# A change to a kernel

A Trainium2 kernel in raw Bass. Each change is traced through the code before it is run; then its result is given, and at the end why.

## The inputs

From the reference program:

~~~python
D_MODEL = 1024
BATCH = 1
SEQ = 256
DEPTH = 1
DEC_BATCH = 1
DEC_SEQ = 256
PAST_LEN = 128
PLE_DIM = 256
EPS = 1e-6
CONV_K = 4
SSD_HEADS = 16
SSD_HEAD_DIM = 64
SSD_INNER = SSD_HEADS * SSD_HEAD_DIM
SSD_GROUPS = 4
SSD_STATE = 128
SSD_XBC = SSD_INNER + 2 * SSD_GROUPS * SSD_STATE
SSD_CHUNK = 128
GDN_HEADS = 8
GDN_HEAD_DIM = 128
GDN_INNER = GDN_HEADS * GDN_HEAD_DIM
GDN_CHUNK = 64
PEER_HEADS = 8
PEER_KEYS = 128
PEER_EXPERTS = PEER_KEYS * PEER_KEYS
PEER_QDIM = 256
PEER_TOPK = 16
PEER_BLOCK = 128
IN_SIZES = (SSD_INNER, SSD_XBC, 2 * SSD_HEADS, 3 * GDN_INNER, GDN_INNER, 2 * GDN_HEADS, 2 * GDN_HEADS, D_MODEL, D_MODEL)
IN_COLS = sum(IN_SIZES)
IN_SPLITS = tuple(int(s) for s in np.cumsum(IN_SIZES)[:-1])
kernel_name = 'hybrid_bissd_bigdn_peer_encoder'
~~~

The reference program's inputs, by name, type and shape:

~~~text
x_prompt: float32 [1, 256, 1024]
x_sample: float32 [1, 256, 1024]
p_prompt: float32 [1, 1, 256, 256]
p_sample: float32 [1, 1, 256, 256]
norm_mix: float32 [1, 1024]
w_in: float32 [1, 1024, 9280]
ssd_conv_w: float32 [1, 4, 2048]
ssd_conv_b: float32 [1, 2048]
ssd_a_log: float32 [1, 2, 16]
ssd_dt_bias: float32 [1, 2, 16]
ssd_d: float32 [1, 16]
ssd_norm: float32 [1, 1024]
w_ssd_out: float32 [1, 1024, 1024]
gdn_conv_w: float32 [1, 4, 3072]
gdn_a_log: float32 [1, 2, 8]
gdn_dt_bias: float32 [1, 2, 8]
gdn_norm: float32 [1, 128]
w_gdn_out: float32 [1, 1024, 1024]
w_out: float32 [1, 1024, 1024]
norm_ffn: float32 [1, 1024]
peer_query: float32 [1, 1024, 2048]
peer_keys: float32 [1, 8, 2, 128, 128]
expert_u: float32 [1, 16384, 1024]
expert_v: float32 [1, 16384, 1024]
norm_ple: float32 [1, 1024]
w_ple_gate: float32 [1, 1024, 1024]
w_ple_proj: float32 [1, 256, 1024]
norm_final: float32 [1024]
~~~

## The kernel

This version passes the check below. Parts that the changes do not touch are left out, as marked.

~~~python
import collections
import numpy as np
import concourse.bass as bass
from concourse import mybir
from concourse.alu_op_type import AluOpType as ALU
ACT = mybir.ActivationFunctionType
AX = mybir.AxisListType
F32 = mybir.dt.float32
F32R = mybir.dt.float32r
U32 = mybir.dt.uint32
P = 128
SEQS = 2
L = 256
T = SEQS * L
TT = T // P
TS = L // P
# ... lines 17 to 20 left out
SSD_H, SSD_P, SSD_G, SSD_N = 16, 64, 4, 128
SSD_R = SSD_H // SSD_G
GDN_H, GDN_D = 8, 128
PEER_H, PEER_K, TOPK = 8, 128, 16
NHZ = 2 * PEER_H
HK = PEER_H * TOPK
CW = 512
N_CONV = (SSD_H * SSD_P + 2 * SSD_G * SSD_N + 3 * GDN_H * GDN_D) // P
NEG = -3.0e38
DENSE = 3
# ... lines 31 to 38 left out
COL_SSDN = COL_PLE + KT
COL_GDNN = COL_SSDN + KT
COLS = COL_GDNN + 1
ROW_BIAS = 0
# ... lines 43 to 54 left out
class Steps:
    def __init__(self, eng, sem):
        self.eng, self.sem, self.base, self.k, self.i, self.per = eng, sem, 0, 0, None, 0
    def loop(self, i, per):
        self.i, self.per, self.base, self.k = i, per, self.base + self.k, 0
    def end(self, trips):
        assert self.k == self.per, (self.k, self.per)
        self.base, self.k, self.i = self.base + trips * self.per, 0, None
    def value(self):
        return self.base + self.k if self.i is None else self.i * self.per + (self.base + self.k)
    def done(self, ins):
        self.k += 1
        ins.then_inc(self.sem, 1)
        self.eng.wait_ge(self.sem, self.value())
def hold(eng, m, sem, value):
    eng.wait_ge(sem, value)
    eng.sem_inc(m.held[eng.engine], 1)
class Region:
    def __init__(self, nc, start, end):
        self.nc, self.at, self.end = nc, start, end
    def take(self, name, shape, dt=F32):
        size = 4 * int(np.prod(shape[1:]))
        size += -size % 32
        assert self.at + size <= self.end, (name, self.at + size - self.end)
        t = self.nc.alloc_sbuf_tensor_at(f"{name}_sb", shape, dt, offset=self.at)
        self.at += size
        return t
# ... lines 82 to 86 left out
AT_XT, AT_OG, AT_CH, AT_WORK, AT_END = 57.25, 73.25, 89.25, 169.25, 222.5
# ... lines 88 to 93 left out
def build(nc, ins, outs):
    m = M()
    m.ins, m.outs, m.sems = ins, outs, []
    base = nc.sbuf_base + -nc.sbuf_base % 64
    def sem(name):
        m.sems.append(nc.alloc_semaphore(name=name))
        return m.sems[-1]
    def region(start, end):
        return Region(nc, base + int(start * KB), base + int(end * KB))
    m.sem, m.region = sem, region
    m.held = {e.engine: nc.alloc_semaphore(name=n) for e, n in ((nc.scalar, "act_passed_a_wait"), (nc.gpsimd, "pool_passed_a_wait"), (nc.vector, "dve_passed_a_wait"))}
    r = region(0, AT_XT)
    m.sq = r.take("squares", [P, len(SQUARES), P])
# ... lines 107 to 109 left out
    h_at = r.at
    m.h = r.take("h", [P, TT, D])
    m.h_region = lambda: Region(nc, h_at, h_at + 16 * KB)
    rows_at = r.at
    m.nh = r.take("n_high", [P, KT, T], F32R)
    m.nl = r.take("n_low", [P, KT, T], F32R)
    m.rows = nc.alloc_sbuf_tensor_at("expert_rows_sb", [P, ROW_SLOTS, D], F32, offset=rows_at)
    m.stat = r.take("stat", [P, 3, TT])
# ... lines 118 to 124 stand in the diff
    expert_stages(nc, m)
    end_stage(nc, m)
def products(pe, out, stationary, moving, ready=lambda k: None):
# ... lines 128 to 132 left out
        last = pe.matmul(out, al, bh, start=False, stop=k == n - 1)
    return last
def sq(m, name):
    return m.sq[:, SQUARES.index(name), :]
def sq_pair(m, name, mid):
    n = SQUARES.index(name)
    return m.sq[:, n:n + 2, :].unsqueeze(2).broadcast_to([P, 2, mid, P])
def end_stage(nc, m):
    nc.clear_and_free_semaphores(m.sems)
    m.sems = []
# ... lines 143 to 145 left out
        self.nc, self.m, self.col = nc, m, col
        self.xs = region.take(f"{tag}_scaled", [P, TT, D])
        (self.sq_done, self.ms_done, self.root_done, self.vec, self.scaled, self.turned, self.high_done, self.out_done) = (
            m.sem(f"{tag}_{x}") for x in ("squares_done", "mean_done", "root_done", "vector_steps", "scaled_done", "turned",
                                          "high_done", "low_done"))
    def act(self, act, ready=lambda tt: None, between=lambda: None):
        m = self.m
        for tt in range(TT):
# ... lines 154 to 164 left out
        m, st = self.m, Steps(dve, self.vec)
# ... lines 166 to 169 left out
        for tt in range(TT):
# ... lines 171 to 178 left out
        for tt in range(TT):
# ... lines 180 to 184 left out
class NormTiles(NormT):
# ... lines 186 to 195 left out
        for tt in range(1, TT):
# ... lines 197 to 204 left out
    def dve(self, dve, ready=lambda: None):
        m, st = self.m, Steps(dve, self.vec)
# ... lines 207 to 215 left out
        for tt in range(1, TT):
# ... lines 217 to 220 left out
        for kt in range(KT):
            dve.wait_ge(self.high_done, kt + 1)
            dve.scalar_tensor_tensor(m.nl[:, kt, :], m.ps[:, kt, :], m.colp[:, self.col + kt:self.col + kt + 1],
                                     bits32(m.nh[:, kt, :]), ALU.mult, ALU.subtract).then_inc(self.out_done, 1)
def mixer_stages(nc, m):
    m.xt = m.region(AT_XT, AT_OG).take("ssd_tokens", [P, TT, D])
    at = lambda tile, name, dt: m.region(AT_CH + 2 * tile, AT_CH + 2 * tile + 8).take(f"first_{name}", [P, KT // 2, CW], dt)
    m.first_w, m.first_low, m.first_high = at(CH_K, "weights", F32), at(CH_K, "low", F32R), at(CH_Q, "high", F32R)
    m.og = m.region(AT_OG, AT_CH).take("gdn_tokens", [P, TT, D])
    m.ch = m.region(AT_CH, AT_WORK).take("channels", [P, N_CONV, T])
    r = m.region(AT_END - 4.25, AT_END)
    m.small = r.take("small", [P, TT, 64])
# ... lines 233 to 239 stand in the diff
        stage(nc, m)
        end_stage(nc, m)
def log1p_coeffs():
    return [1.0 / (2 * n + 1) for n in range(0, 10)]
CH_X, CH_K, CH_V, CH_Q, CH_B, CH_C = 0, 8, 16, 24, 32, 36
def project_stage(nc, m):
    m.vt = m.ch[:, CH_X:CH_X + 8, :].rearrange("p (t a) n -> p t (a n)", t=TT)
    m.kt = m.ch[:, CH_V:CH_V + 8, :].rearrange("p (t a) n -> p t (a n)", t=TT)
    norm = NormTiles(nc, m, m.region(AT_CH, AT_WORK), "mix_norm", COL_MIX)
    x_in = [m.sem(f"tokens{tt}_loaded") for tt in range(TT)]
    eye_in, col_in, const_in = m.sem("eye_loaded"), m.sem("columns_loaded"), m.sem("constants_loaded")
# ... lines 251 to 253 left out
    NH = GDN_H
# ... lines 255 to 262 left out
    small_r, w_r, split_r = m.region(AT_XT, AT_OG), m.region(AT_OG, AT_CH), m.region(AT_WORK, AT_END - 4.25)
# ... lines 264 to 267 left out
    tab = small_r.take("a_coefficients", [P, 48])
    small_t = small_r.take("small_t", [64, T])
    s2 = split_r.take("squares_of", [P, SQUARED, T])
    wh, wl = split_r.take("w_high", [P, 2, KT, CC], F32R), split_r.take("w_low", [P, 2, KT, CC], F32R)
    norms = split_r.take("norms_of", [P, T])
# ... lines 273 to 279 stand in the diff
    ws_in, small_high, small_low = m.sem("w_small_loaded"), m.sem("w_small_high"), m.sem("w_small_low")
    high, low = m.sem("w_high_done"), m.sem("w_low_done")
# ... lines 282 to 286 left out
    squared, summed, rooted, inverted, spread, scaled = (
        m.sem(x) for x in ("qk_squared", "qk_summed", "qk_rooted", "qk_inverted", "qk_spread", "qk_scaled"))
    split_h, split_l = m.sem("norms_high_done"), m.sem("norms_low_done")
    made, zeroed = m.sem("selectors_made"), m.sem("strip_zeroed")
    rows_turned, rows_copied, rows_stored = (m.sem(f"sum_rows_{x}") for x in ("turned", "copied", "stored"))
    turned, copied = m.sem("turned"), [m.sem(f"turned_copied_{x}") for x in ("act", "dve")]
# ... lines 293 to 307 left out
        half, tt = divmod(r, TT)
# ... lines 309 to 321 left out
    with nc.Block() as block:
        @block.sync
        def _(sp):
# ... lines 325 to 327 left out
            def load(c):
                sp.dma_start(w[:, c % 2, :, :], weights_of(c)).then_inc(w_in[c % 2], 16)
# ... lines 330 to 332 left out
            sp.dma_start(m.sq[:, 0, :], sq_src[:, 0, :]).then_inc(eye_in, 16)
# ... lines 334 to 341 left out
            sp.dma_start(m.rowp[:, :], m.ins["row_params"].broadcast_to([P, ROWS])).then_inc(const_in, 16)
            sp.dma_start(m.sq[:, 1:len(SQUARES), :], sq_src[:, 1:len(SQUARES), :]).then_inc(const_in, 16)
            sp.wait_ge(part_low, 2)
            load(2)
            for c in range(3, CHUNKS):
                sp.wait_ge(low, c - 2)
                load(c)
                if c == 14:
                    sp.wait_ge(rows_copied, 1)
                    sp.dma_start(m.sum_rows, sum_rows[:, :]).then_inc(rows_stored, 16)
            sp.wait_ge(rows_stored, 16)
        @block.gpsimd
        def _(pool):
            pool.memset(m.eps[:, :], EPS)
            pool.memset(strip[:, :], 0.0).then_inc(zeroed, 1)
            pool.wait_ge(zeroed, 1)
            pool.memset(strip[:, NH - 1:NH], 1.0).then_inc(made, 1)
            for h in range(2):
                ks = slice(h * HALF, (h + 1) * HALF)
                pool.wait_ge(part_high, h + 1)
                pool.tensor_tensor(wl[:, 0, ks, :], w[:, 0, ks, :], bits32(wh[:, 0, ks, :]), ALU.subtract).then_inc(part_low, 1)
            pool.wait_ge(small_high, 1)
            pool.tensor_tensor(wsl[:, :, :], ws[:, :, :], bits32(wsh[:, :, :]), ALU.subtract).then_inc(small_low, 1)
            for c in range(1, CHUNKS):
                pool.wait_ge(high, c)
                pool.tensor_tensor(wl[:, c % 2, :, :], w[:, c % 2, :, :], bits32(wh[:, c % 2, :, :]), ALU.subtract).then_inc(low, 1)
                if c == 4:
                    pool.wait_ge(eye_in, 16)
                    pool.tensor_copy(rows[:, :, :], sq(m, "eye")[:, 0:NH].unsqueeze(2).broadcast_to([P, NH, P])).then_inc(made, 1)
        @block.tensor
        def _(pe):
# ... lines 373 to 399 left out
            for t in range(N_CONV):
# ... lines 401 to 411 left out
                if k is not None:
# ... lines 413 to 418 left out
                    pe.matmul(m.ps[:, 4, :], strip[:, NH - 1 - j:NH - 1 - j + P], s2[:, k % SQUARED, :], start=j == 0,
                              stop=j == NH - 1).then_inc(summed, 1)
                if t == DECAYS_AT:
                    pe.wait_ge(const_in, 32)
                    pe.wait_ge(dve_small, 1)
                    g = m.decay[:, :, :].rearrange("p t (a n) -> p t a n", n=16)
                    for n, mask in enumerate(("le", "ge", "gt", "lt")):
                        part = g[:, :, 1:3, :] if n % 2 else g[:, :, 0:3:2, :]
                        last = pe.matmul(m.ps[:, 5, n * P:(n + 1) * P].rearrange("p (t a n) -> p t a n", a=2, n=16), sq(m, mask), part,
                                         start=True, stop=True)
                    last.then_inc(gate_out, 1)
                if t == ROWS_AT:
# ... lines 431 to 437 stand in the diff
                    base, _, half, tt = turn(g)
                    if base == CH_K:
# ... lines 440 to 444 left out
                    if g == ROWS_TURN:
                        pe.wait_ge(rows_copied, 1)
# ... lines 447 to 449 left out
                    last.then_inc(turned, 1)
            spreads(N_CONV)
        @block.scalar
        def _(act):
            def split(c):
                act.wait_ge(w_in[c % 2], 16 * (c // 2 + c % 2))
                act.activation(wh[:, c % 2, :, :], w[:, c % 2, :, :], ACT.Copy).then_inc(high, 1)
# ... lines 457 to 482 left out
            for t in range(N_CONV):
# ... lines 484 to 498 left out
                if t == 3:
                    act.wait_ge(const_in, 32)
                    act.activation(tab[:, :], m.rowp[:, ROW_ALOG:ROW_ALOG + 48], ACT.Exp).then_inc(exped, 1)
                    act.wait_ge(gate_steps, 3)
                    act.activation(tmp[:, 2, :, :], tmp[:, 1, :, :], ACT.Exp).then_inc(exped, 1)
                    act.wait_ge(small_out, 1)
                    act.activation(m.small[:, :, 48:64], m.small[:, :, 48:64], ACT.Sigmoid)
                for n in range(2):
                    if t == NORMS_AT[n]:
                        act.wait_ge(summed, (n + 1) * NH)
                        act.activation(norms[:, :], m.ps[:, 4, :], ACT.Sqrt, bias=m.eps[:, 0:1]).then_inc(rooted, 1)
                    if t == NORMS_AT[n] + 1:
                        act.wait_ge(inverted, n + 1)
                        act.activation(norms_h[:, :], norms[:, :], ACT.Copy).then_inc(split_h, 1)
                if t == DECAYS_AT + 1:
# ... lines 514 to 527 stand in the diff
        def _(dve):
            st, sm = Steps(dve, dve_s), Steps(dve, gate_steps)
            bias = m.rowp[:, ROW_BIAS:ROW_BIAS + 48].unsqueeze(1).broadcast_to([P, TT, 48])
            z, nz, e, s, q = (tmp[:, n, :, :] for n in range(5))
            def gates_first():
                dve.wait_ge(small_out, 1)
                dve.wait_ge(const_in, 32)
                sm.done(dve.tensor_tensor(z, m.small[:, :, 0:48], bias, ALU.add))
                sm.done(dve.tensor_scalar(nz, z, -1.0, None, ALU.mult))
                sm.done(dve.tensor_tensor(nz, nz, z, ALU.min))
            def gates_second():
# ... lines 539 to 545 left out
                for c in co[-2:0:-1]:
                    sm.done(dve.scalar_tensor_tensor(q, q, c, e, ALU.add, ALU.mult))
                sm.done(dve.scalar_tensor_tensor(q, q, co[0], s, ALU.add, ALU.mult))
                sm.done(dve.tensor_scalar(z, z, 0.0, None, ALU.max))
                sm.done(dve.scalar_tensor_tensor(m.small[:, :, 0:48], q, 2.0, z, ALU.mult, ALU.add))
                sm.done(dve.tensor_scalar(tab[:, :], tab[:, :], -1.0, None, ALU.mult))
                dve.tensor_tensor(m.decay[:, :, :], m.small[:, :, 0:48], tab[:, :].unsqueeze(1).broadcast_to([P, TT, 48]),
                                  ALU.mult).then_inc(dve_small, 1)
            def copies(t):
                for g in turns_behind(t):
                    if g % 2 == 1:
                        _, out, half, tt = turn(g)
                        dve.wait_ge(turned, g + 1)
# ... lines 559 to 565 left out
            for t in range(N_CONV):
# ... lines 567 to 570 left out
                for n in range(2):
# ... lines 572 to 574 left out
                    if t == NORMS_AT[n] + 2:
                        dve.wait_ge(split_h, n + 1)
                        dve.tensor_tensor(norms_l[:, :], norms[:, :], bits32(norms_h[:, :]), ALU.subtract).then_inc(split_l, 1)
                if t == DECAYS_AT + 2:
                    dve.wait_ge(act_small, 1)
                    dve.tensor_scalar(m.ned[:, :, :, :], m.edk[:, 0:2, :, :], -1.0, None, ALU.mult)
                    for c in range(TS):
                        w = m.reach[:, c:TT:TS, :]
# ... lines 583 to 591 stand in the diff
                        scale(n)
                y = m.ch[:, t, :].rearrange("p (s l) -> p s l", l=L)
                x = m.ps[:, t % BANKS, :].rearrange("p (s l) -> p s l", l=L)
                dve.wait_ge(taps0, t + 1)
                for n, (k, lo, hi) in enumerate(((0, 2, 0), (1, 1, 0), (3, 0, 1))):
                    yy = y[:, :, lo:L - hi]
                    xx = x[:, :, 0:L - lo] if lo else x[:, :, hi:L]
# ... lines 599 to 607 left out
class SideGates:
    PER = 2
    TRIPS = 4
# ... lines 611 to 619 left out
    def sp(self, sp, beside=lambda q: None):
        n = self.PER * self.TRIPS
        sp.sem_inc(self.stored, 16)
        def load(q):
            chunk, f = divmod(self.first + q, 4)
            a, half = divmod(chunk, 2)
            src = self.m.ins["w_gates"][4 * a + 2 + half].rearrange("p (k n) -> p k n", n=CW)[:, :, f * P:(f + 1) * P]
            sp.dma_start(self.w[:, :, :], src).then_inc(self.loaded, 16)
# ... lines 628 to 661 left out
def ssd_stage(nc, m):
    regions = [m.region(AT_OG, AT_CH), m.region(AT_WORK, AT_END - 4.25)]
    per = lambda name, shape: [regions[1].take(f"{name}{s}", shape) for s in range(SEQS)]
    sems = lambda name: [m.sem(f"ssd_{name}{s}") for s in range(SEQS)]
    sum_rows = [regions[0].take(f"decay_rows{s}", [P, 2, SSD_R, L]) for s in range(SEQS)]
# ... lines 667 to 669 left out
    (rows_in, scored, b_turned, b_copied, masked, limited, decayed, scaled, mixed, x_done, skip_done, state_done, state_copied,
     far_done, far_scaled, y_done, y_taken, out_done) = (
        sems(x) for x in ("rows_loaded", "scored", "b_turned", "b_copied", "scores_masked", "limited", "decayed",
# ... lines 673 to 682 left out
    WIDE = SSD_R * SSD_P
    x_of = lambda g, s: m.xt[:, TS * s:TS * s + TS, g * WIDE:(g + 1) * WIDE]
    by_head = lambda x: x.rearrange("p t (h c) -> p t h c", c=SSD_P)
# ... lines 686 to 692 stand in the diff
                    sp.dma_start(sum_rows[s][:, d, :, :], src).then_inc(rows_in[s], 16)
            def beside(q):
                if q + SEQS < len(UNITS):
                    g, s = UNITS[q + SEQS]
                    sp.wait_ge(limited[s], g)
                    load(g, s)
            for g, s in UNITS[:SEQS]:
                load(g, s)
            side.sp(sp, beside)
        @block.scalar
        def _(act):
            def turned(g, s):
# ... lines 705 to 707 left out
                act.activation(bt[s][:, :, :], turns, ACT.Copy).then_inc(b_copied[s], 1)
            def backward(g, s):
                act.wait_ge(masked[s], g + 1)
                if g:
                    act.wait_ge(y_done[s], g)
                for t in range(TS):
                    for h in range(SSD_R):
                        col = SSD_H + g * SSD_R + h
                        last = act.activation(mix[s][:, t, h, :], sc[s][:, 1, t, :], ACT.Copy, scale=m.small[:, TS * s + t, col:col + 1])
                last.then_inc(scaled[s], 1)
            def decays(g, s):
                act.wait_ge(limited[s], g + 1)
# ... lines 720 to 726 stand in the diff
                if g:
                    act.wait_ge(far_done[s], g)
                act.activation(state[s][:, :, :], far(s), ACT.Copy).then_inc(state_copied[s], 1)
            act.sem_inc(side.copied, 1)
            turned(0, 0)
            backward(0, 0)
# ... lines 733 to 766 left out
        def _(pe):
# ... lines 768 to 793 left out
            def within(g, s):
# ... lines 795 to 797 left out
                for t in range(TS):
                    for h in range(SSD_R):
                        at = (t * SSD_R + h) * SSD_P
# ... lines 801 to 818 left out
        def _(dve):
            st = Steps(dve, dve_s)
            def masks(g, s):
                dve.wait_ge(scored[s], g + 1)
                for d in range(2):
                    last = dve.tensor_tensor(sc[s][:, d, :, :], scores(s), sq(m, "ge" if d else "le").unsqueeze(1).broadcast_to([P, TS, P]),
                                             ALU.mult)
                last.then_inc(masked[s], 1)
            def limits(g, s):
                dve.wait_ge(rows_in[s], 32 * (g + 1))
                for t in range(TS):
# ... lines 830 to 836 stand in the diff
                dve.wait_ge(scaled[s], g + 1)
                for t in range(TS):
                    for h in range(SSD_R):
                        col = g * SSD_R + h
                        last = dve.scalar_tensor_tensor(mix[s][:, t, h, :], sc[s][:, 0, t, :], m.small[:, TS * s + t, col:col + 1],
                                                        mix[s][:, t, h, :], ALU.mult, ALU.add)
                st.done(last)
                dve.wait_ge(decayed[s], g + 1)
                dve.tensor_tensor(mix[s][:, :, :, :], mix[s][:, :, :, :], e[s][:, :, :, :], ALU.mult).then_inc(mixed[s], 1)
            def finish(g, s):
                dve.wait_ge(far_done[s], g + 1)
                if g:
                    dve.wait_ge(out_done[s], g)
# ... lines 850 to 853 left out
                dve.wait_ge(y_done[s], g + 1)
# ... lines 855 to 865 left out
def gdn_stage(nc, m):
    NL = len(LEVELS)
    HEADS = 2
    TRIPS = GDN_H // HEADS
    lanes = [(hh, s) for hh in range(HEADS) for s in range(SEQS)]
    U = range(len(lanes))
    spare = m.region(AT_CH + 2 * CH_B, AT_CH + 2 * N_CONV)
    work = m.region(AT_WORK, AT_END - 4.25)
    def per(name, shape):
        size = 4 * int(np.prod(shape[1:]))
        return [(spare if spare.at + size <= spare.end else work).take(f"gdn_{name}{u}", shape) for u in U]
# ... lines 877 to 895 stand in the diff
    piece_in = [m.sem(f"first_piece{k}_loaded") for k in range(KT // 2)]
    piece_high = m.sem("first_piece_high")
    CLEAR = 16
    whole = lambda u: m.ps[:, u, :]
    whole4 = lambda u: m.ps[:, u, :].rearrange("p (i c) -> p i c", c=P)
    part4 = lambda u: m.ps[:, 4 + u % 3, u // 3 * L:(u // 3 + 1) * L].rearrange("p (i c) -> p i c", c=P)
    LAST = len(lanes) - 1
# ... lines 903 to 907 left out
    pair = lambda x: x.unsqueeze(1).broadcast_to([P, TS, P])
    level = lambda b: pair(sq(m, f"lvl{b}").bitcast(U32))
# ... lines 910 to 921 stand in the diff
                    clear(6 + q // 4)
                if q == 6:
                    for u in U:
                        sp.wait_ge(staged[u], TRIPS)
# ... lines 926 to 930 left out
        def _(act):
            act.sem_inc(side.copied, 1)
            with act.Fori(0, TRIPS) as i:
                for u in U:
                    hh, s = lanes[u]
                    hold(act, m, ks_done[u], i + 1)
                    for n, base in enumerate((CH_K, CH_Q)):
                        last = act.activation(kq[u][:, n:n + 1, :], m.ch[:, bass.ds(i * HEADS + (hh + base), 1), s * L:(s + 1) * L],
                                              ACT.Copy)
# ... lines 940 to 947 stand in the diff
                    act.activation(both(vn[u]), kk[:, :, 1, :], ACT.Copy).then_inc(qk_copied[u], 1)
                    hold(act, m, out_done[u], i + 1)
                    act.activation(invs[u][:, :, :], pair(sq(m, "eye")), ACT.Copy).then_inc(eye_laid[u], 1)
                for u in U:
                    hh, s = lanes[u]
# ... lines 953 to 957 left out
                for lv in range(NL):
                    for u in U:
                        act.wait_ge(y_done[u], i * NL + (lv + 1))
                        act.activation(y[u], whole4(u)[:, 2:4, :], ACT.Copy).then_inc(y_copied[u], 1)
# ... lines 962 to 973 left out
                for u in U:
                    act.wait_ge(s_done[u], i + 1)
                    act.activation(st8[u], both(whole4(u)), ACT.Copy).then_inc(s_copied[u], 1)
                for u in U:
                    hold(act, m, w_done[u], i + 1)
# ... lines 979 to 982 left out
            for k in range(KT // 2):
                act.wait_ge(piece_in[k], 16)
# ... lines 985 to 1001 stand in the diff
                        pool.wait_ge(inv_done[u], i * (NL + 1) + (lv + 1))
                        pool.tensor_tensor(second_part[u], invs[u][:, :, :], pair(halves[:, lv, :]), ALU.mult).then_inc(second_done[u], 1)
                for u in U[:LAST]:
                    pool.wait_ge(inv_done[u], (i + 1) * (NL + 1))
# ... lines 1006 to 1011 stand in the diff
            for u in U:
                dve.sem_inc(out_done[u], 1)
            dve.memset(nought[:, :], 0.0).then_inc(nought_made, 1)
            def lower(i, u):
                dve.wait_ge(inv_done[u], (i + 1) * (NL + 1))
                dve.tensor_tensor(invt[u][:, 0:2, :], invs[u][:, :, :], pair(sq(m, "le")), ALU.mult).then_inc(split_done[u], 1)
            with dve.Fori(0, TRIPS) as i:
                st.loop(i, 2 * len(lanes))
                beta = lambda u, it: m.small[:, TS * lanes[u][1] + it % 2, bass.ds(i * HEADS + (48 + lanes[u][0] + it // 2 * GDN_H), 1)]
                side.low(dve, i, 0)
                for u in U:
                    dve.wait_ge(masked[u], i + 1)
                    dve.wait_ge(qk_copied[u], i + 1)
                    kk = whole(u).rearrange("p (c a n) -> p c a n", c=2, a=2)
                    for it in range(4):
                        last = dve.scalar_tensor_tensor(at[u][:, it, :], qk[u][:, it, :], beta(u, it), kk[:, it % 2, 0, :],
# ... lines 1028 to 1031 left out
                    dve.copy_predicated(invs[u][:, :, :], level(1), both(at[u])).then_inc(inv_done[u], 1)
                dve.wait_ge(halves_in, 16)
                for lv in range(NL):
                    for u in U:
                        dve.wait_ge(turned[u], i * NL + (lv + 1))
                        dve.tensor_tensor(first_part[u][:, :, :], both(whole4(u)), pair(halves[:, lv, :]), ALU.mult).then_inc(first_done[u], 1)
                    if lv == 2:
                        side.low(dve, i, 1)
                    if lv in WEIGHED_AT:
# ... lines 1041 to 1044 left out
                        last.then_inc(weighed[u], 1)
                    for u in U:
                        hold(dve, m, p_done[u], i * NL + (lv + 1))
                        dve.copy_predicated(invs[u][:, :, :], level(LEVELS[lv]), part4(u)).then_inc(inv_done[u], 1)
# ... lines 1049 to 1051 left out
                dve.tensor_tensor(invt[LAST][:, 2:4, :], invs[LAST][:, :, :], pair(sq(m, "ge")), ALU.mult).then_inc(split_done[LAST], 1)
                for u in U:
                    hh, s = lanes[u]
                    if u == 0:
                        for w in U:
                            dve.wait_ge(split_done[w], i * 2 + 2)
                    dve.wait_ge(ks_done[u], i + 2)
                    for n, it in enumerate(second):
                        t, c = TS * s + it % 2, bass.ds(i * HEADS + (hh + n * GDN_H), 1)
                        ks = whole4(u)
                        dve.scalar_tensor_tensor(z[u][:, n, :], ks[:, 2 * n, :], m.ned[:, n, t, c],
                                                 m.vt[:, t, bass.ds(i * (HEADS * P) + hh * P, P)], ALU.mult, ALU.add)
                        last = dve.tensor_scalar(oq[u][:, it % 2, :], ks[:, 2 * n + 1, :], m.edk[:, n, t, c], None, ALU.mult)
                    last.then_inc(z_done[u], 1)
                for u in U:
                    hh, s = lanes[u]
                    dve.wait_ge(o_done[u], i + 1)
                    dve.tensor_tensor(m.og[:, TS * s:TS * s + TS, bass.ds(i * (HEADS * P) + hh * P, P)], both(whole4(u)),
                                      oq[u][:, :, :], ALU.add).then_inc(out_done[u], 1)
            st.end(TRIPS)
            for k in range(KT // 2):
                dve.wait_ge(piece_high, k + 1)
                dve.tensor_tensor(m.first_low[:, k, :], m.first_w[:, k, :], bits32(m.first_high[:, k, :]), ALU.subtract)
# ... lines 1075 to 1094 stand in the diff
                    last.then_inc(kq_done[u], 1)
                side.pe(pe, i, 0, 0, AHEAD)
                for u in U:
                    pe.wait_ge(qk_copied[u], i + 1)
                for lv in range(NL):
                    for u in U:
                        if lv == 0 and u == LAST:
                            side.pe(pe, i, 0, AHEAD, 3 * KT)
                        pe.wait_ge(inv_done[u], i * (NL + 1) + (lv + 1))
                        for c in range(TS):
                            last = pe.transpose(whole4(u)[:, c, :], invs[u][:, c, :], sq(m, "eye"))
                        last.then_inc(turned[u], 1)
                    if lv == 3:
                        side.pe(pe, i, 1, 0, 18)
                    for u in U:
                        pe.wait_ge(first_done[u], i * NL + (lv + 1))
                        for c in range(TS):
                            last = pe.matmul(whole4(u)[:, 2 + c, :], at[u][:, c, :], first_part[u][:, c, :], start=True, stop=True)
                        last.then_inc(y_done[u], 1)
# ... lines 1114 to 1122 left out
                for u in U:
                    hh, s = lanes[u]
# ... lines 1125 to 1163 left out
class Stream:
# ... lines 1165 to 1171 left out
    def sp(self, sp, others=lambda n: None):
        for n in range(2 * len(self.chunks)):
# ... lines 1174 to 1179 left out
            src = self.chunks[n // 2][:, j * half:(j + 1) * half]
            sp.dma_start(self.w[:, j, :, :], src.rearrange("p (k n) -> p k n", n=CW)).then_inc(self.loaded[j], 16)
    def high(self, act, n):
        if n < self.ready or n >= 2 * len(self.chunks):
            return
        j, pair = n % 2, n // 2
# ... lines 1186 to 1203 left out
    def pe(self, pe, pair, banks, free, x, token_major, ready=lambda kt: None):
# ... lines 1205 to 1230 left out
def merge_programs(m):
# ... lines 1232 to 1250 left out
    (silu, gated, squared, reduced, meaned, rooted, dve_s, scaled, turned, t_high, t_out, sig, mixed, m_high, m_low, added) = (
        m.sem(f"merge_{x}") for x in ("silu", "z_multiplied", "squared", "reduced", "meaned", "rooted", "dve_steps", "scaled",
                                      "turned", "turned_high", "turned_low", "gate_sigmoid", "mixed", "merged_high",
                                      "merged_low", "added"))
# ... lines 1255 to 1301 left out
    def scalar(act):
# ... lines 1303 to 1329 left out
        for a in range(2):
            for kt in range(KT):
                act.wait_ge(turned, KT * a + kt + 1)
                col = COL_GDNN if a else COL_SSDN + kt
# ... lines 1334 to 1341 left out
    def vector(dve):
        st = Steps(dve, dve_s)
# ... lines 1344 to 1373 left out
        for a in range(2):
            for kt in range(KT):
                dve.wait_ge(t_high, KT * a + kt + 1)
                col = COL_GDNN if a else COL_SSDN + kt
# ... lines 1378 to 1397 left out
        for tt in range(TT):
# ... lines 1399 to 1413 left out
        for tt in range(TT):
# ... lines 1415 to 1424 left out
        m, st = self.m, Steps(dve, self.vec)
# ... lines 1426 to 1439 left out
        for tt in range(2, TT):
# ... lines 1441 to 1537 left out
def up_stage(nc, m, g_dense, a_dense, down, opening, merge):
# ... lines 1539 to 1551 left out
    ORDER = [(0, h, h + 1) for h in range(UNIT)] + BY_ROUND[1:] + LAST_TILES
    HEADS = [(tt, h) for tt, h0, h1 in ORDER if tt < DENSE for h in range(h0, h1)]
    PLACED = {head: n + 1 for n, head in enumerate(HEADS)}
    r = m.region(AT_SCORES + 32, AT_END - KB_DOWN)
    take = lambda name, shape, dt=F32: r.take(f"up_{name}", shape, dt)
# ... lines 1557 to 1561 left out
    part_f, sums, token = take("part_f", [P, HK]), take("sums", [P, PEER_H]), take("token", [P, TT])
    chosen, at_fs = take("chosen", [P, 2, HK]), take("place", [P, DENSE + 1, HK])
    gates, place = take("gates", [P, DENSE, HK]), take("gate_at", [P, DENSE, HK], U32)
    summed = take("gates_summed", [P, DENSE, HK])
    sem = lambda name: m.sem(f"up_{name}")
# ... lines 1567 to 1578 left out
        st = Steps(dve, dve_s)
# ... lines 1580 to 1603 left out
        st.done(dve.tensor_reduce(token[:, 0:1], sq(m, "gt"), AX.X, ALU.add))
        for tt in range(1, TT):
# ... lines 1606 to 1608 left out
        for c, (tt, h0, h1) in enumerate(ORDER):
# ... lines 1610 to 1681 left out
    def sync(sp):
        def load(j):
            sp.dma_start(u[:, j % RING, :, :].rearrange("p k i -> p (k i)"), eu[j]).then_inc(u_in[j % RING], 16)
# ... lines 1685 to 1721 left out
    def gpsimd(pool):
        def scatter(tt, h):
# ... lines 1724 to 1726 left out
            for k in range(h * TOPK, (h + 1) * TOPK):
                at = bass.IndirectOffsetOnAxis(ap=place[:, tt, k:k + 1], axis=0)
# ... lines 1729 to 1731 left out
        for n, (tt, h) in enumerate(rounds):
# ... lines 1733 to 1781 left out
        self.v_high, self.v_low, self.weighed, self.w_high, self.w_low = v_high, v_low, weighed, w_high, w_low
# ... lines 1783 to 1816 left out
def down_stage(nc, m, down, g_dense, a_dense):
    KP = PLE // P
    JB = DOWN_J
# ... lines 1820 to 1822 left out
    take = lambda name, shape, dt=F32: r.take(f"down_{name}", shape, dt)
# ... lines 1824 to 1833 left out
    sums = lambda u: (m.h[:, DENSE + u, :], odd[:, u, :])
# ... lines 1835 to 1843 left out
    sem = lambda name: m.sem(f"down_{name}")
# ... lines 1845 to 1847 left out
     meaned, rooted, y_done, stored, p_in, gain_in, dve_s) = (
# ... lines 1849 to 1851 left out
    prod, weighed, w_high, w_low, v_high, v_low, picked_w, taken, zeroed = (
        sem(x) for x in ("products", "weighed", "w_high_done", "w_low_done", "v_high_done", "v_low_done",
                         "picked_weights_done", "rows_taken", "odd_zeroed"))
# ... lines 1855 to 1866 left out
    with nc.Block() as block:
# ... lines 1868 to 1898 left out
        def _(pool):
            def picks(n):
                for u in range(PICK):
                    for k in range(n * JB, (n + 1) * JB):
                        at = bass.IndirectOffsetOnAxis(ap=m.a_at[:, u, k:k + 1], axis=0)
                        pool.indirect_dma_start(picked[:, u, k:k + 1], None, gelus, at).then_inc(gelu_in[n % 2], 16)
            def rows(n):
                for u in range(PICK):
                    for q in range(JB):
# ... lines 1908 to 1911 left out
                        at = bass.IndirectOffsetOnAxis(ap=m.v_row[:, u, n * JB + q:n * JB + q + 1], axis=0)
# ... lines 1913 to 1928 left out
        def _(dve):
# ... lines 1930 to 1948 left out
            def rows(i, b):
# ... lines 1950 to 2215 left out
def layouts(**a):
# ... lines 2217 to 2221 left out
    at = np.cumsum([0, 1024, 2048, 32, 3072, 1024, 16, 16, 1024, 1024])
# ... lines 2223 to 2225 left out
    small = np.concatenate([part(2), part(5), part(6)], axis=1)
    taps = np.concatenate([f["ssd_conv_w"][0], f["gdn_conv_w"][0]], axis=1)
    bias = np.concatenate([f["ssd_conv_b"][0], np.zeros(3 * GDN_H * GDN_D, np.float32)])
# ... lines 2229 to 2252 left out
def program(nc, arrays):
    ins = {k: nc.dram_tensor(k, a.shape, F32, kind="ExternalInput").ap() for k, a in arrays.items()}
# ... lines 2255 to 2264 left out
~~~

## The check

Each version is built for the chip and then run in the instruction-level simulator with its race detector on. The run must end, and the outputs must be finite and agree with the reference within bounds. A version can fail by a data race, a semaphore race, a deadlock, NaN or inf, wrong values, a read of memory that it has not written, or a refusal by the build. The simulator fills memory that was never written with NaN and refuses most reads of bytes that still belong to an earlier tile.

## Change 1, to the kernel above

~~~diff
--- before.py
+++ after.py
@@ -118,7 +118,7 @@
     m.eps = r.take("eps", [P, 1])
     m.ps = nc.alloc_psum_tensor("ps", [P, 8, CW], F32)
     m.gate_pre = nc.dram_tensor("gate_pre", (SIDE, P, T), F32, kind="Internal").ap()
-    m.sum_rows = nc.dram_tensor("decay_sum_rows", (2 * SSD_H, T), F32, kind="Internal").ap()
+    m.sum_rows = nc.dram_tensor("decay_sum_rows", (48, T), F32, kind="Internal").ap()
     m.gain_row = nc.dram_tensor("ple_gain_row", (1, D), F32, kind="Internal").ap()
     m.g_dense = nc.dram_tensor("g_dense", (PEER_K, P, TD), F32, kind="Internal").ap()
     mixer_stages(nc, m)
@@ -233,7 +233,6 @@
     m.decay = r.take("decay", [P, TT, 48])
     m.edk = r.take("gdn_decays", [P, 4, TT, 16])
     m.ned = r.take("gdn_neg_decay", [P, 2, TT, 16])
-    m.sums = r.take("ssd_decay_sums", [P, TT, 2 * SSD_H])
     m.reach = r.take("ssd_reach", [P, TT, SSD_H])
     m.kept = r.take("ssd_kept", [P, TT, SSD_H])
     for stage in (project_stage, ssd_stage, gdn_stage):
@@ -273,7 +272,7 @@
     norms_h, norms_l = (split_r.take(f"norms_{x}", [P, T], F32R) for x in ("high", "low"))
     strip = split_r.take("column_strip", [P, NH - 1 + P])
     rows = split_r.take("row_selectors", [P, NH, P], F32R)
-    sum_rows = split_r.take("sum_rows", [2 * SSD_H, T])
+    sum_rows = split_r.take("sum_rows", [48, T])
     w_in = [m.sem(f"w_slot{j}_loaded") for j in range(2)]
     part_in = [m.sem(f"w_first{h}_loaded") for h in range(2)]
     part_high, part_low = m.sem("w_first_high_done"), m.sem("w_first_low_done")
@@ -431,7 +430,7 @@
                     pe.wait_ge(act_small, 1)
                     pe.wait_ge(copied[0], 4)
                     for tt in range(TT):
-                        last = pe.transpose(m.ps[0:2 * SSD_H, 6, tt * P:(tt + 1) * P], m.sums[:, tt, :], sq(m, "eye"))
+                        last = pe.transpose(m.ps[0:48, 6, tt * P:(tt + 1) * P], m.decay[:, tt, :], sq(m, "eye"))
                     last.then_inc(rows_turned, 1)
                 spreads(t)
                 for g in turns_behind(t):
@@ -514,14 +513,16 @@
                     act.wait_ge(gate_out, 1)
                     sums = m.ps[:, 5, :].rearrange("p (n t a c) -> p n t a c", n=4, t=TT, a=2)
                     for n in range(2):
-                        act.activation(m.sums[:, :, n * SSD_H:(n + 1) * SSD_H], sums[:, n, :, 0, :], ACT.Copy)
+                        act.activation(m.decay[:, :, n * SSD_H:(n + 1) * SSD_H], sums[:, n, :, 0, :], ACT.Copy)
+                        at = 2 * SSD_H + n * GDN_H
+                        act.activation(m.decay[:, :, at:at + GDN_H], sums[:, n, :, 1, n * GDN_H:(n + 1) * GDN_H], ACT.Copy)
                     for c in range(TS):
                         act.activation(m.reach[:, c:TT:TS, :], sums[:, 2 + c, c:TT:TS, 0, :], ACT.Exp)
                         act.activation(m.kept[:, c:TT:TS, :], sums[:, 1 - c, c:TT:TS, 0, :], ACT.Exp)
                     act.activation(m.edk[:, :, :, :], sums[:, :, :, 1, :], ACT.Exp).then_inc(act_small, 1)
                 if t == ROWS_AT:
                     act.wait_ge(rows_turned, 1)
-                    act.activation(sum_rows[:, :], m.ps[0:2 * SSD_H, 6, :], ACT.Copy).then_inc(rows_copied, 1)
+                    act.activation(sum_rows[:, :], m.ps[0:48, 6, :], ACT.Copy).then_inc(rows_copied, 1)
             silu(N_CONV - 1)
             copies(N_CONV - 1)
         @block.vector
@@ -583,9 +584,10 @@
                         dve.tensor_tensor(w, w, m.small[:, c:TT:TS, c * SSD_H:(c + 1) * SSD_H], ALU.mult)
                 if t == ROWS_AT + 2:
                     dve.wait_ge(rows_turned, 1)
-                    forward, backward = m.sums[:, :, 0:SSD_H], m.sums[:, :, SSD_H:2 * SSD_H]
-                    st.done(dve.tensor_tensor(backward, backward, forward, ALU.subtract))
-                    dve.tensor_scalar(forward, forward, -1.0, None, ALU.mult)
+                    for at, n in ((0, SSD_H), (2 * SSD_H, GDN_H)):
+                        forward, backward = m.decay[:, :, at:at + n], m.decay[:, :, at + n:at + 2 * n]
+                        st.done(dve.tensor_tensor(backward, backward, forward, ALU.subtract))
+                        dve.tensor_scalar(forward, forward, -1.0, None, ALU.mult)
                 if t:
                     copies(t - 1)
                     for n in spreads_behind(t - 1):
@@ -686,7 +688,7 @@
     with nc.Block() as block:
         @block.sync
         def _(sp):
-            rows = m.sum_rows.rearrange("(d h) t -> d h t", d=2)
+            rows = m.sum_rows[0:2 * SSD_H].rearrange("(d h) t -> d h t", d=2)
             def load(g, s):
                 for d in range(2):
                     src = rows[d, heads(g), s * L:(s + 1) * L].unsqueeze(0).broadcast_to([P, SSD_R, L])
@@ -720,7 +722,7 @@
                 for t in range(TS):
                     for h in range(SSD_R):
                         col = g * SSD_R + h
-                        last = act.activation(e[s][:, t, h, :], e[s][:, t, h, :], ACT.Exp, bias=m.sums[:, TS * s + t, col:col + 1])
+                        last = act.activation(e[s][:, t, h, :], e[s][:, t, h, :], ACT.Exp, bias=m.decay[:, TS * s + t, col:col + 1])
                 last.then_inc(decayed[s], 1)
             def states(g, s):
                 act.wait_ge(state_done[s], g + 1)
@@ -830,7 +832,7 @@
                     for h in range(SSD_R):
                         col = SSD_H + g * SSD_R + h
                         forward, backward = (sum_rows[s][:, d, h, t * P:(t + 1) * P] for d in range(2))
-                        last = dve.scalar_tensor_tensor(e[s][:, t, h, :], backward, m.sums[:, TS * s + t, col:col + 1], forward,
+                        last = dve.scalar_tensor_tensor(e[s][:, t, h, :], backward, m.decay[:, TS * s + t, col:col + 1], forward,
                                                         ALU.subtract, ALU.min)
                 last.then_inc(limited[s], 1)
             def mixes(g, s):
@@ -877,19 +879,21 @@
     halves = work.take("gdn_halves", [P, NL, P])
     sems = lambda name: [m.sem(f"gdn_{name}{u}") for u in U]
     kq = per("kq", [P, 2, L])
-    steps, e, at, qk = (per(x, [P, 4, P]) for x in ("steps", "decay", "a_t", "qk"))
+    sum_rows, e, at, qk = (per(x, [P, 4, P]) for x in ("sum_rows", "decay", "a_t", "qk"))
+    forward, backward = [x[:, 0:2, :] for x in sum_rows], [x[:, 2:4, :] for x in sum_rows]
     vn, kd, first_part, invs = per("v_new", [P, 4, P]), per("k_dec", [P, 2, P]), per("first_part", [P, 2, P]), per("inverse_t", [P, 2, P])
     items = lambda x: x[:, :, :].rearrange("p (d c) n -> p d c n", d=2)
     both = lambda x: x[:, 0:2, :]
     y, invt = [x[:, 2:4, :] for x in e], e
     second_part, st8 = [x[:, 2:4, :] for x in at], [x[:, 2:4, :] for x in at]
     z, oq = first_part, invs
-    (staged, kq_done, stepped, summed, decayed, weighed, eye_laid, inv_done, turned, first_done, second_done, y_done, y_copied,
+    (staged, kq_done, rows_in, limited, decayed, weighed, eye_laid, inv_done, turned, first_done, second_done, y_done, y_copied,
      masked, qk_copied, p_done, split_done, u_done, vn_done, kd_done, s_done, s_copied, ks_done, z_done, w_done, o_done, out_done) = (
-        sems(x) for x in ("staged", "kq", "steps_made", "summed", "decayed", "weighed", "eye_laid",
+        sems(x) for x in ("staged", "kq", "rows_loaded", "limited", "decayed", "weighed", "eye_laid",
                           "inv_t_done", "inv_turned", "first_part", "second_part", "y_done", "y_copied", "masked", "qk_copied", "p_done", "inv_split",
                           "tv_done", "v_new_done", "k_dec_done", "state_done", "state_copied", "ks_done", "z_done", "tz_done",
                           "o_done", "out_done"))
+    pool_s = m.sem("gdn_pool_steps")
     dve_s, halves_in = m.sem("gdn_dve_steps"), m.sem("gdn_halves_loaded")
     nought = work.take("nought", [P, TD])
     cleared, nought_made = m.sem("gate_cells_cleared"), m.sem("nought_made")
@@ -910,12 +914,23 @@
     with nc.Block() as block:
         @block.sync
         def _(sp):
+            rows = m.sum_rows[2 * SSD_H:48].rearrange("(d h) t -> h d t", d=2)
+            def load(i):
+                for u in U:
+                    hh, s = lanes[u]
+                    if i:
+                        sp.wait_ge(decayed[u], i)
+                    src = rows[i * HEADS + hh, :, s * L:(s + 1) * L].unsqueeze(0).broadcast_to([P, 2, L])
+                    sp.dma_start(sum_rows[u][:, :, :].rearrange("p (d c) n -> p d (c n)", d=2), src).then_inc(rows_in[u], 16)
+            load(0)
             sp.dma_start(halves[:, :, :], m.ins["halves"].rearrange("p (n c) -> p n c", c=P)).then_inc(halves_in, 16)
             sp.wait_ge(nought_made, 1)
             def clear(q):
                 sp.dma_start(m.g_dense[q * CLEAR:(q + 1) * CLEAR].rearrange("j i t -> i j t"),
                              nought[:, :].unsqueeze(1).broadcast_to([P, CLEAR, TD])).then_inc(cleared, 16)
             def beside(q):
+                if q % 2 == 0 and q // 2 + 1 < TRIPS:
+                    load(q // 2 + 1)
                 if q < 6:
                     clear(q)
                 if q in (2, 4):
@@ -940,8 +955,12 @@
                     last.then_inc(staged[u], 1)
                 side.high(act, i, 0)
                 for u in U:
-                    act.wait_ge(summed[u], i + 2)
-                    act.activation(e[u][:, :, :], whole4(u), ACT.Exp).then_inc(decayed[u], 1)
+                    hh, s = lanes[u]
+                    act.wait_ge(limited[u], i + 1)
+                    for c in range(TS):
+                        sums = m.decay[:, TS * s + c, bass.ds(i * HEADS + (2 * SSD_H + hh), 1)]
+                        last = act.activation(e[u][:, c, :], backward[u][:, c, :], ACT.Exp, bias=sums)
+                    last.then_inc(decayed[u], 1)
                 for u in U:
                     act.wait_ge(kq_done[u], i + 1)
                     kk = whole(u).rearrange("p (c a n) -> p c a n", c=2, a=2)
@@ -985,17 +1004,20 @@
                 act.activation(m.first_high[:, k, :], m.first_w[:, k, :], ACT.Copy).then_inc(piece_high, 1)
         @block.gpsimd
         def _(pool):
+            st = Steps(pool, pool_s)
             with pool.Fori(0, TRIPS) as i:
+                st.loop(i, len(lanes))
                 for u in U:
                     hh, s = lanes[u]
-                    hold(pool, m, summed[u], i + 1)
-                    for d in range(2):
-                        g = m.decay[:, TS * s:TS * s + TS, bass.ds(i * HEADS + (32 + hh + d * GDN_H), 1)].broadcast_to([P, TS, P])
-                        last = pool.tensor_tensor(steps[u][:, 2 * d:2 * d + 2, :], g, pair(sq(m, "ge" if d else "le")), ALU.mult)
-                    last.then_inc(stepped[u], 1)
+                    hold(pool, m, rows_in[u], i * 16 + 16)
+                    d = m.decay[:, TS * s:TS * s + TS, bass.ds(i * HEADS + (2 * SSD_H + GDN_H + hh), 1)].broadcast_to([P, TS, P])
+                    st.done(pool.tensor_tensor(backward[u], backward[u], d, ALU.subtract))
+                    pool.tensor_tensor(backward[u], backward[u], forward[u], ALU.min).then_inc(limited[u], 1)
                 for u in U:
+                    hold(pool, m, out_done[u], i + 1)
                     pool.wait_ge(decayed[u], i + 1)
-                    pool.tensor_tensor(items(qk[u]), items(e[u]), sq_pair(m, "le", 2), ALU.mult).then_inc(masked[u], 1)
+                    pool.tensor_tensor(items(qk[u]), both(e[u]).unsqueeze(1).broadcast_to([P, 2, TS, P]), sq_pair(m, "le", 2),
+                                       ALU.mult).then_inc(masked[u], 1)
                 pool.wait_ge(halves_in, 16)
                 for lv in range(NL):
                     for u in U:
@@ -1006,6 +1028,7 @@
                     pool.wait_ge(y_copied[u], (i + 1) * NL)
                     pool.wait_ge(p_done[u], (i + 1) * NL)
                     pool.tensor_tensor(invt[u][:, 2:4, :], invs[u][:, :, :], pair(sq(m, "ge")), ALU.mult).then_inc(split_done[u], 1)
+            st.end(TRIPS)
         @block.vector
         def _(dve):
             st = Steps(dve, dve_s)
@@ -1075,20 +1098,12 @@
         @block.tensor
         def _(pe):
             for u in U:
-                pe.sem_inc(summed[u], 1)
                 pe.sem_inc(ks_done[u], 1)
             pe.sem_inc(side.filled, 1)
             with pe.Fori(0, TRIPS) as i:
                 for u in U:
+                    pe.wait_ge(staged[u], i + 1)
                     pe.wait_ge(out_done[u], i + 1)
-                    pe.wait_ge(stepped[u], i + 1)
-                    for d in range(2):
-                        last = pe.matmul(whole(u)[:, d * L:(d + 1) * L], sq(m, "lt" if d else "gt"),
-                                         steps[u][:, 2 * d:2 * d + 2, :].rearrange("p c n -> p (c n)"), start=True, stop=True)
-                    last.then_inc(summed[u], 1)
-                for u in U:
-                    pe.wait_ge(staged[u], i + 1)
-                    pe.wait_ge(decayed[u], i + 1)
                     for c in range(TS):
                         last = pe.matmul(whole(u)[:, c * L:(c + 1) * L].rearrange("p (a n) -> p a n", a=2),
                                          kq[u][:, 0, c * P:(c + 1) * P], kq[u][:, :, c * P:(c + 1) * P], start=True, stop=True)
~~~

### Trace

1. Hunks in order.
 - DRAM `decay_sum_rows` grows from 32 to 48 rows.
 - `m.sums` goes; its users move to `m.decay` [P, TT, 48].
 - SBUF `sum_rows` in the project stage becomes [48, T].
 - PE transposes `m.decay[:, tt, :]` into `m.ps[0:48, 6, ...]`.
 - ACT writes `m.decay` from bank 5: columns 0:16, 16:32, 32:40, 40:48. It copies 48 rows out of bank 6.
 - DVE differences and negates two column pairs.
 - SSD reads rows 0:32 and `m.decay`.
 - GDN: `steps` becomes `sum_rows`; `stepped` and `summed` become `rows_in` and `limited`; `pool_s` is new.
 - GDN SP loads rows. ACT takes a biased Exp into `e[0:2]`. Pool subtracts and takes a min, and `masked` broadcasts `e`. PE loses the step matmuls and the `decayed` wait.

2. Is `m.decay` overwritten while something still needs its raw values? Its raw readers are the PE gate matmuls, whose last one carries `last.then_inc(gate_out, 1)`. ACT has `act.wait_ge(gate_out, 1)` before its copies. DVE's raw write precedes those matmuls through `dve_small`. The GDN reader of raw columns 32:48 was the removed Pool line. Among printed lines no raw reader remains.

3. Are the gdn columns the right ones? `g` has a = 3 groups of 16. For n = 0, mask "le", groups 0:3:2 are 0 and 2; for n = 1, mask "ge", groups 1 and 2. In `sums`, a = 1 is the gdn group: c 0:8 forward, 8:16 backward, as the removed `32 + hh + d * GDN_H` also had it. n = 0 copies c 0:8 to column 32, n = 1 copies c 8:16 to column 40. All 48 columns are written before `act_small`, carried by the later Exp on the same FIFO engine.

4. Transpose and rows: `m.decay[:, tt, :]` is [128, 48], giving [48, 128] at columns tt*128 of bank 6, within 512. The output now touches quadrants 0 and 1. PE waits `copied[0]` at 4 first, and the ROWS_TURN group waits `rows_copied`. The copy, the [48, T] tile and the DRAM tensor agree. The tile takes 2048 bytes per partition as before, so space does not grow; dropping `m.sums` frees 512.

5. DVE at ROWS_AT + 2 waits `rows_turned`, so PE has read the unmodified sums. The first pass does backward -= forward through `st.done`, then forward *= -1; the second does the same on 32:40 and 40:48. Each subtraction completes before its forward half is overwritten. `Steps` is outside a loop there, so an extra `done` only raises the awaited value. SSD then reads columns 0:32 with the meaning `m.sums` had.

6. GDN arithmetic. DRAM rows 32:48 as `(d h) t -> h d t` give [8, 2, 512]. For trip 0, u = 0, row 0 gives [2, 256], broadcast to [P, 2, 256]; the destination viewed `p d (c n)` is [P, 2, 256]. Hence x[:, 0:2] is forward, x[:, 2:4] backward. Trip 3, hh = 1 selects row 7, the last. Pool computes B_i - (B_j - F_j), min F_i, and ACT adds -F_j. For i >= j this is F_i - F_j; for i < j it is B_i - B_j, since the gates are negative. Both are at most about 0, so Exp stays finite. The old matmul gave the same sums: "gt" against "le" sums j < k <= i. One tile now serves both directions, and `sq_pair(m, "le", 2)` separates them as before. Column 40 + 2i + hh ends at 47, and the bias column 32 + 2i + hh at 39.

7. Can the loads race their readers? `load(0)` has no predecessor in this stage. `load(i)` waits `decayed[u]` >= i: ACT's Exp of trip i - 1, which followed `limited`, which followed Pool's reads of both halves. Calls: q = 0 loads 1, q = 2 loads 2, q = 4 loads 3, and q = 6 fails 4 < TRIPS. Pool awaits 16, 32, 48, 64. One DMA per `rows_in[u]` is in flight, so partial increments, about which the Trainium skill's DMA page warns, cannot mix. Storage in DRAM was completed by `sp.wait_ge(rows_stored, 16)`.

8. Pool's two dependent ops: `st.done` waits `pool_s` at i*4 + k, and k reaches 4 with `per` = 4, so `end` asserts true. The second op therefore sees the first one's result. Operands are SBUF only, which GpSimd may touch.

9. Does the removed PE chain leave a buffer unguarded? `summed` used to imply `out_done`. For `e[0:2]`, an alias of `invt[:, 0:2]`: ACT at trip i + 1 writes it after its own earlier `hold(act, m, w_done[u], i + 1)`, the T·z product. DVE's `lower` and Pool's split precede PE's use of `invt`. Some PE lines there are left out, so whether T·z is the last reader of `invt` is not printed; the name `tz_done` and the `split_done` and z order point to it. ACT no longer touches `e[2:4]` in this Exp, so `y` and the upper split lose a writer.

10. `qk` and `at`: Pool now has `hold(pool, m, out_done[u], i + 1)` before `masked`. DVE gives one increment at the start and one per trip, so trip 1 waits for 2, the end of trip 0. `at` is written after `masked`, so it inherits this. Bank u: PE waits `out_done` before the kq matmuls, after DVE's last read of the bank; no Exp reads PSUM now, so the dropped `decayed` wait guarded nothing that remains.

11. Could SP and ACT wait on each other? At `beside(0)` SP waits for `decayed` 1, which follows `side.high(act, i, 0)` on ACT, which needs side load 0. If the side load for q precedes `beside(q)`, loads 0, 2 and 4 are already issued at `load(1)`, `load(2)`, `load(3)`. The loop that calls `beside` is left out, so its order is not printed. Trip 1's other needs (rows from `beside(0)`, side piece 1 for the end of trip 0) come earlier in SP's order. Pool's new `out_done` wait concerns the previous trip only, so it makes no cycle. `limited` starts without a seed and is awaited at i + 1, consistent with the removed `pe.sem_inc(summed[u], 1)`.

12. Operand forms: the ACT bias is a [P, 1] SBUF operand at a loop-held column; DVE already takes such scalars, and the ScalarE page allows per-partition pointers. The masked op is [P, 2, 2, 128] on all operands. The semaphore count grows by one, `pool_s`.

13. Weighing: no printed fault was found. The riskiest new access is ACT's Exp into `e[0:2]` over the previous trip's `invt`, closed by `hold(act, m, w_done[u], i + 1)`. The leading residual danger is a hang at the new `decayed` wait on SP, should the unseen loop call `beside` before its load. The forecast is a pass.

Verdict before the run: it passes the check (chance of passing: 77 in 100).

### Result

The version was refused by the build.

~~~text
AssertionError: tensor_tensor on nc.gpsimd: min with in0 dt.float32, in1 dt.float32 and out dt.float32 has no Pool-engine datapath: with a floating-point out the Pool engine runs only pow, or add, subtract and mult on floating-point inputs (neuron-cc: NCC_IBIR766 "the Pool engine only supports pow/add/subtract/mult for float TensorTensor", or NCC_IXCG966 / NCC_IXCG083 when in0 is a 32- or 64-bit integer); use nc.vector.tensor_tensor
  line 124, in build: mixer_stages(nc, m)
  line 239, in mixer_stages: stage(nc, m)
  line 1005, in gdn_stage: @block.gpsimd
  line 1015, in _: pool.tensor_tensor(backward[u], backward[u], forward[u], ALU.min).then_inc(limited[u], 1)
~~~

## Trying a fix

The message says that `tensor_tensor` on `nc.gpsimd` with `min`, float32 inputs and a float32 out has no Pool datapath; only pow, add, subtract and mult are left there. Line 1015, called through 1005, 239 and 124, is the added `pool.tensor_tensor(backward[u], backward[u], forward[u], ALU.min)`. Step 8 tested the operands' memory, not the operation. The subtract above it is legal. The repair can compute min(B_i - (B_j - F_j), F_i) on another engine; it must come after `rows_in` and raise `limited` before ACT's Exp. DVE can do both operations in one `scalar_tensor_tensor` per chunk, as the SSD stage does, with column 40 + 2i + hh as its scalar. That needs no handover from Pool, so `pool_s` and its `Steps` go too. The other printed Pool arithmetic is subtract or mult.

~~~diff
--- before.py
+++ after.py
@@ -894,5 +894,4 @@
                           "tv_done", "v_new_done", "k_dec_done", "state_done", "state_copied", "ks_done", "z_done", "tz_done",
                           "o_done", "out_done"))
-    pool_s = m.sem("gdn_pool_steps")
     dve_s, halves_in = m.sem("gdn_dve_steps"), m.sem("gdn_halves_loaded")
     nought = work.take("nought", [P, TD])
@@ -1005,13 +1004,5 @@
         @block.gpsimd
         def _(pool):
-            st = Steps(pool, pool_s)
             with pool.Fori(0, TRIPS) as i:
-                st.loop(i, len(lanes))
-                for u in U:
-                    hh, s = lanes[u]
-                    hold(pool, m, rows_in[u], i * 16 + 16)
-                    d = m.decay[:, TS * s:TS * s + TS, bass.ds(i * HEADS + (2 * SSD_H + GDN_H + hh), 1)].broadcast_to([P, TS, P])
-                    st.done(pool.tensor_tensor(backward[u], backward[u], d, ALU.subtract))
-                    pool.tensor_tensor(backward[u], backward[u], forward[u], ALU.min).then_inc(limited[u], 1)
                 for u in U:
                     hold(pool, m, out_done[u], i + 1)
@@ -1029,5 +1020,4 @@
                     pool.wait_ge(p_done[u], (i + 1) * NL)
                     pool.tensor_tensor(invt[u][:, 2:4, :], invs[u][:, :, :], pair(sq(m, "ge")), ALU.mult).then_inc(split_done[u], 1)
-            st.end(TRIPS)
         @block.vector
         def _(dve):
@@ -1043,4 +1033,12 @@
                 beta = lambda u, it: m.small[:, TS * lanes[u][1] + it % 2, bass.ds(i * HEADS + (48 + lanes[u][0] + it // 2 * GDN_H), 1)]
                 side.low(dve, i, 0)
+                for u in U:
+                    hh, s = lanes[u]
+                    hold(dve, m, rows_in[u], i * 16 + 16)
+                    for c in range(TS):
+                        d = m.decay[:, TS * s + c, bass.ds(i * HEADS + (2 * SSD_H + GDN_H + hh), 1)]
+                        last = dve.scalar_tensor_tensor(backward[u][:, c, :], backward[u][:, c, :], d, forward[u][:, c, :],
+                                                        ALU.subtract, ALU.min)
+                    last.then_inc(limited[u], 1)
                 for u in U:
                     dve.wait_ge(masked[u], i + 1)
~~~

No Pool min remains, and DVE already runs this subtract and min pair in the SSD stage. `limited` still rises once per trip and lane, before DVE waits for `masked`; ACT reaches its wait after the same side piece, so no cycle is visible. DVE's own `Steps` count is untouched, and no space is added. What remains are faults that the build refusal hid: SP's `decayed` waits inside an unprinted loop, and reuse of `e` behind `w_done`. Chance of passing: 84 in 100.

The patched version passed the check.

The run confirms that the build takes the float min on DVE and that nothing the refusal had hidden fails the check; the patched version was not run on a chip. It cures the fault and keeps the change's purpose. It gives up Pool's share of the limits, which now stand in DVE's program behind `side.low(dve, i, 0)`. Whether `hold` was needed there rather than a plain wait was not tested alone.

## Why change 1 failed

The deciding rule comes from the build's message: which engine may run an elementwise op depends on the ALU operation and the dtypes, not only on the memory that holds the operands. Before the change Pool only multiplied at this place, `g` by a mask, and the sums were formed on PE, so no min was needed. The passing kernel's printed `tensor_tensor` min, on `nz` and `z`, runs on DVE.

The trace in hindsight. Step 8 went wrong. It closed with "Operands are SBUF only, which GpSimd may touch", and so tested memory and ordering but not whether GpSimd has the operation. Step 12, on operand forms, looked at the ACT bias and the masked shape and again passed over the min. The printed code gave a hint, though not the rule: every other Pool `tensor_tensor` printed is a subtract or a mult, and the same subtract and min in the SSD stage run on DVE as one `scalar_tensor_tensor`. That should have made a new Pool operation an open question.

Step 13's leading danger, a hang at SP's `decayed` wait, was not the cause: the patched version keeps that wait and passed. Steps 6 and 10 hold.

To carry over. When a change puts a new tensor_tensor on GpSimd, check the ALU operation together with the dtypes: with a floating-point out only pow, or add, subtract and mult on floating-point inputs, are accepted, so a float `tensor_tensor` min must go to another engine, such as the Vector engine.
